# A change to a kernel

A Trainium2 kernel in raw Bass. Each change is traced through the code before it is run; then its result is given, and at the end why.

## The inputs

From the reference program:

~~~python
D_MODEL = 1024
BATCH = 1
SEQ = 1024
DEPTH = 1
MEM_LEN = 256
SB_HEADS = 8
SB_HEAD_DIM = D_MODEL // 16
SB_WIDTH = SB_HEADS * SB_HEAD_DIM
SB_BLOCK = 128
RET_HEADS = 4
RET_QK_DIM = D_MODEL // 8
RET_V_DIM = 2 * RET_QK_DIM
RET_QK_WIDTH = RET_HEADS * RET_QK_DIM
RET_V_WIDTH = RET_HEADS * RET_V_DIM
RET_CHUNK = 128
ROPE_BASE = 10000.0
N_BRANCHES = 2
OFF_SB_Q = 0
OFF_SB_K = OFF_SB_Q + SB_WIDTH
OFF_SB_V = OFF_SB_K + SB_WIDTH
OFF_RET_Q = OFF_SB_V + SB_WIDTH
OFF_RET_K = OFF_RET_Q + RET_QK_WIDTH
OFF_RET_V = OFF_RET_K + RET_QK_WIDTH
OFF_RET_G = OFF_RET_V + RET_V_WIDTH
OFF_GATE = OFF_RET_G + RET_V_WIDTH
IN_WIDTH = OFF_GATE + N_BRANCHES * D_MODEL
MEM_HEADS = 4
MEM_HEAD_DIM = D_MODEL // MEM_HEADS
FFN_HIDDEN = -(-8 * D_MODEL // (3 * 256)) * 256
DN_ALPHA = (2.0 * DEPTH) ** 0.25
DN_BETA = (8.0 * DEPTH) ** -0.25
LN_EPS = 1e-5
kernel_name = "hybrid_stickbreak_retention_deepnorm"
_drawn_inputs = setup_inputs
def setup_inputs(seed: int = 0) -> dict:
    key = jax.random.key(seed)
    ks = jax.random.split(key, 24)
    nrm = lambda k, shape: jax.random.normal(k, shape, jnp.float32)
    def dense(k, fan_in, fan_out, scale=1.0):
        return nrm(k, (DEPTH, fan_in, fan_out)) * (fan_in ** -0.5) * scale
    gain = lambda k: 1.0 + 0.02 * nrm(k, (DEPTH, D_MODEL))
    bias = lambda k, n: 0.02 * nrm(k, (DEPTH, n))
    col_scale = jnp.concatenate([
        jnp.ones((OFF_SB_V,), jnp.float32),
        jnp.full((SB_WIDTH,), DN_BETA, jnp.float32),
        jnp.ones((2 * RET_QK_WIDTH,), jnp.float32),
        jnp.full((RET_V_WIDTH,), DN_BETA, jnp.float32),
        jnp.ones((RET_V_WIDTH + N_BRANCHES * D_MODEL,), jnp.float32)])
    mem_kv_scale = jnp.concatenate([jnp.ones((D_MODEL,), jnp.float32),
                                    jnp.full((D_MODEL,), DN_BETA, jnp.float32)])
    return {
        "x": nrm(ks[0], (BATCH, SEQ, D_MODEL)),
        "mem": nrm(ks[1], (BATCH, MEM_LEN, D_MODEL)),
        "w_in": dense(ks[2], D_MODEL, IN_WIDTH) * col_scale,
        "b_gate": bias(ks[3], N_BRANCHES * D_MODEL),
        "w_sb_o": dense(ks[4], SB_WIDTH, D_MODEL),
        "w_ret_o": dense(ks[5], RET_V_WIDTH, D_MODEL),
        "w_mix_o": dense(ks[6], D_MODEL, D_MODEL, DN_BETA),
        "ln1_g": gain(ks[7]),
        "ln1_b": bias(ks[8], D_MODEL),
        "w_mem_q": dense(ks[9], D_MODEL, D_MODEL),
        "w_mem_kv": dense(ks[10], D_MODEL, 2 * D_MODEL) * mem_kv_scale,
        "w_mem_o": dense(ks[11], D_MODEL, D_MODEL, DN_BETA),
        "ln2_g": gain(ks[12]),
        "ln2_b": bias(ks[13], D_MODEL),
        "w_ffn_in": dense(ks[14], D_MODEL, 2 * FFN_HIDDEN, DN_BETA),
        "w_ffn_out": dense(ks[15], FFN_HIDDEN, D_MODEL, DN_BETA),
        "ln3_g": gain(ks[16]),
        "ln3_b": bias(ks[17], D_MODEL),
    }
def setup_inputs(seed=0):
    import zlib
    import numpy as np
    out = dict(_drawn_inputs(seed))
    spreads = {}
    factors = {'b_gate': 38.346,
     'ln1_g': 7.769,
     'ln1_b': 8.092,
     'ln2_g': 7.929,
     'ln2_b': 7.542,
     'ln3_g': 8.162,
     'ln3_b': 8.212}
    for name, (base, spread) in spreads.items():
        noise = np.random.default_rng([zlib.crc32(name.encode()), seed]).standard_normal(out[name].shape)
        drawn = base * np.exp(spread * noise) if base else spread * noise
        out[name] = __import__('jax').numpy.asarray(drawn.astype(out[name].dtype))
    for name, factor in factors.items():
        out[name] = (out[name] * factor).astype(out[name].dtype)
    return out
~~~

## The kernel

This version passes the check below. Parts that the changes do not touch are left out, as marked.

~~~python
from contextlib import ExitStack
import numpy as np
import concourse.bass as bass
from concourse import mybir
ALU = mybir.AluOpType
ACT = mybir.ActivationFunctionType
F32 = mybir.dt.float32
F32R = mybir.dt.float32r
AX_X = mybir.AxisListType.X
P = 128
D = 1024
SEQ = 1024
HALF = 512
KT = D // P
MEM = 256
SB_HEADS, SB_DIM = 8, 64
SB_PAIRS = SB_HEADS // 2
SB_WIDTH = SB_HEADS * SB_DIM
RET_HEADS, RET_QK, RET_V = 4, 128, 256
RET_WIDTH = RET_HEADS * RET_V
MEM_HEADS, MEM_DIM = 4, 256
FFN = 2816
FFN_TILES = FFN // P
FFN_PARTS = (8, 7, 7)
ALPHA = 2.0 ** 0.25
EPS = 1e-5
QT = SEQ // P
MASKED = -1e30
BLK_SB_Q, BLK_SB_K, BLK_SB_V = 0, 4, 8
BLK_RET_Q, BLK_RET_K, BLK_RET_V, BLK_RET_G = 12, 16, 20, 28
BLK_GATE_SB, BLK_GATE_RET = 36, 44
CH_RET, CH_GRET, CH_SB, CH_GSB, CH_MIX, CH_MEM, CH_MO, CH_FFN = 0, 24, 40, 56, 64, 72, 96, 104
U_RET, U_GRET, U_SB, U_GSB, U_MIX, U_MEM, U_MO, U_FFN = 0, 40, 56, 136, 148, 156, 180, 188
RU, SU, GU, XU = 10, 20, 6, 6
def f32(ap):
    return ap.bitcast(F32)
def layer_program(nc, xT, memT, stream8, stream7, params, rope, consts, outT):
    ctx = ExitStack()
    with ctx:
        def sem(name):
            return ctx.enter_context(nc.semaphore(name))
        def sb(stack, name, shape, dt=F32):
            return stack.enter_context(nc.sbuf_tensor(name, shape, dt))
        x_hi = sb(ctx, "x_hi", [P, KT, SEQ], F32R)
        x_lo = sb(ctx, "x_lo", [P, KT, SEQ], F32R)
        acc = sb(ctx, "acc", [P, KT, SEQ])
        w_raw = sb(ctx, "w_raw", [P, 2, D])
        w_hi = [sb(ctx, f"w_hi{s}", [P, D], F32R) for s in range(2)]
        w_lo = [sb(ctx, f"w_lo{s}", [P, D], F32R) for s in range(2)]
        par = sb(ctx, "par", [P, 64])
        one = sb(ctx, "one", [P, 1])
        ident = sb(ctx, "ident", [P, P])
# ... lines 53 to 93 left out
                silu_h = sb(s2, "silu_h", [P, SEQ])
                hidden = sb(s2, "hidden", [P, SEQ])
        with ExitStack() as st:
            mem_raw = sb(st, "mem_raw", [P, KT, MEM])
            mem_hi, mem_lo = sb(st, "mem_hi", [P, KT, MEM], F32R), sb(st, "mem_lo", [P, KT, MEM], F32R)
            y_out = None
            with ExitStack() as s2:
                ln_mean2, ln_rstd = sb(s2, "ln_mean2", [P, SEQ]), sb(s2, "ln_rstd", [P, SEQ])
                ln_t = sb(s2, "ln_t", [P, 2, SEQ])
                ln_x = sb(s2, "ln_x", [P, 2, SEQ])
                y_out = sb(s2, "y_out", [P, KT, SEQ])
            with ExitStack() as s2:
                mk_hi, mk_lo = sb(s2, "mk_hi", [P, 2, MEM], F32R), sb(s2, "mk_lo", [P, 2, MEM], F32R)
                mv_T = sb(s2, "mv_T", [P, 2, MEM])
                mv_hi, mv_lo = sb(s2, "mv_hi", [P, 2, MEM_DIM], F32R), sb(s2, "mv_lo", [P, 2, MEM_DIM], F32R)
                mq_hi, mq_lo = sb(s2, "mq_hi", [P, 2, SEQ], F32R), sb(s2, "mq_lo", [P, 2, SEQ], F32R)
                prob = sb(s2, "prob", [P, 4, MEM])
                pT_hi, pT_lo = sb(s2, "pT_hi", [P, 2, HALF], F32R), sb(s2, "pT_lo", [P, 2, HALF], F32R)
                neg_max, row_sum, inv_sum = (sb(s2, n, [P, 4]) for n in ("neg_max", "row_sum", "inv_sum"))
        unit = ctx.enter_context(nc.psum_tensor("unit", [P, 2, SEQ], F32))
        aux = ctx.enter_context(nc.psum_tensor("aux", [P, 4, HALF], F32))
        w_loaded = [sem(f"w_loaded{s}") for s in range(2)]
        w_hi_done, w_split, chunk_started = sem("w_hi_done"), sem("w_split"), sem("chunk_started")
# ... lines 117 to 120 left out
        unit_ready = sem("unit_ready")
        unit_drained = [sem(f"unit_drained{s}") for s in range(2)]
# ... lines 123 to 139 left out
        mem_loaded, mem_hi_done, mem_split = sem("mem_loaded"), sem("mem_hi_done"), sem("mem_split")
        mkq_hi, s_ready, max_ready, neg_ready, exp_done, inv_ready, prob_ready = (
            sem(n) for n in ("mkq_hi", "s_ready", "max_ready", "neg_ready", "exp_done", "inv_ready", "prob_ready"))
        turn_ready, turn_hi, turn_split = sem("turn_ready"), sem("turn_hi"), sem("turn_split")
        silu_read, hid_hi, hid_lo = sem("silu_read"), sem("hid_hi"), sem("hid_lo")
        y_ready, out_stored = sem("y_ready"), sem("out_stored")
# ... lines 146 to 152 left out
        n1, n2, n3 = Norm("n1"), Norm("n2"), Norm("n3")
# ... lines 154 to 177 left out
        def _(pool):
            def split(chunk, count, width):
                with pool.Fori(0, count // 2) as i:
                    for s in range(2):
                        c = i * 2 + (chunk + s)
                        pool.wait_ge(w_loaded[s], i * 16 + (chunk // 2 + 1) * 16)
                        pool.wait_ge(chunk_started, c)
                        pool.tensor_tensor(w_hi[s][:, 0:width], w_raw[:, s, 0:width], one[:].to_broadcast([P, width]),
                                           ALU.mult).then_inc(w_hi_done, 1)
                        pool.wait_ge(w_hi_done, c + 1)
                        pool.tensor_tensor(w_lo[s][:, 0:width], w_raw[:, s, 0:width], f32(w_hi[s][:, 0:width]),
                                           ALU.subtract).then_inc(w_split, 1)
            pool.memset(one[:], 1.0).then_inc(one_ready, 1)
            pool.wait_ge(one_ready, 1)
            for s in range(2):
                pool.wait_ge(w_loaded[s], 16)
                pool.tensor_tensor(w_hi[s][:], w_raw[:, s, :], one[:].to_broadcast([P, D]), ALU.mult
                                   ).then_inc(w_hi_done, 1)
                pool.wait_ge(w_hi_done, s + 1)
                pool.tensor_tensor(w_lo[s][:], w_raw[:, s, :], f32(w_hi[s][:]), ALU.subtract).then_inc(w_split, 1)
            split(2, 140, 8 * P)
            split(142, 8, 7 * P)
            split(150, 14, 8 * P)
            split(164, 8, 7 * P)
        @block.tensor
        def _(pe):
            def triple(out, l_hi, l_lo, r_hi, r_lo, start, stop):
                pe.matmul(out, l_hi, r_lo, start=start, stop=False, skip_group_check=True)
                pe.matmul(out, l_hi, r_hi, start=False, stop=False, skip_group_check=True)
                return pe.matmul(out, l_lo, r_hi, start=False, stop=stop, skip_group_check=True)
            def free_unit(first, per, i, k):
                pe.wait_ge(unit_drained[k % 2], i * (per // 2) + (first // 2 + k // 2))
                return unit[:, k % 2, :]
            def project(chunk, s, outs, hi, lo, kts=KT, w0=0, arrived=None, mid=None):
                pe.wait_ge(w_split, chunk + 1)
                last = None
# ... lines 214 to 230 left out
            def halves(u):
                return [(u[:, h * HALF:(h + 1) * HALF], slice(h * HALF, (h + 1) * HALF)) for h in range(2)]
# ... lines 233 to 256 left out
                def values(t):
                    hf, kb, q0, n = ret_tile(t)
                    u = unit[:, (7 + hf) % 2, :]
                    if kb == 0:
                        free_unit(U_RET, RU, h, 7 + hf)
                    pe.wait_ge(rp_split, h * 12 + (t + 1))
                    last_kb = 3 if hf == 0 else 7
                    for e in range(2):
                        c0 = e * HALF + q0 - hf * HALF
                        x = triple(u[:, c0:c0 + n], rv_hi[:, kb, e * P:(e + 1) * P], rv_lo[:, kb, e * P:(e + 1) * P],
                                   rp_hi[:, t % 2, 0:n], rp_lo[:, t % 2, 0:n], kb == 0, kb == last_kb)
                    if kb == last_kb:
                        x.then_inc(unit_ready, 1)
# ... lines 270 to 297 left out
                    def sbu(k):
                        return free_unit(U_SB + SU * pp, 2 * SU, i, k)
# ... lines 300 to 381 left out
            def residual(m, chunk, first, kts, arrived, stats):
                def sums(count, half, n0, n7):
                    pe.wait_ge(m.stat_split, count)
                    for b, (hi, lo) in enumerate(((st_hi, st_lo), (sqr_hi, sqr_lo))):
                        pe.matmul(aux[:, 2 * b + half, :], ln_ones[:], lo[:], start=n0, stop=False,
                                  skip_group_check=True)
                        x = pe.matmul(aux[:, 2 * b + half, :], ln_ones[:], hi[:], start=False, stop=n7,
                                      skip_group_check=True)
                    x.then_inc(m.sums_taken, 1)
                def body(i, is_first):
                    for j in range(2):
                        mid = None
                        if stats and (j or not is_first):
                            def mid(j=j):
                                sums(i * 4 + (1 if j else -1), 0, bool(is_first and j), False)
                        u = free_unit(first, 2, i, j)
                        last = project(i * 2 + (chunk + j), j, halves(u), a_hi, a_lo, kts=kts, arrived=arrived, mid=mid)
                        last.then_inc(unit_ready, 1)
                        if mid:
                            sums(i * 4 + (2 if j else 0), 1, bool(is_first and j), False)
                if not stats:
                    with pe.Fori(0, 4) as i:
                        body(i, False)
                    return
                body(0, True)
                with pe.Fori(1, 4) as i:
                    body(i, False)
                sums(15, 0, False, True)
                sums(16, 1, False, True)
            residual(n1, CH_MIX, U_MIX, KT, n1.a_split, True)
            with pe.Fori(0, MEM_HEADS) as h:
                pe.wait_ge(mem_split, KT)
                for k in range(2):
                    u = free_unit(U_MEM, XU, h, k)
                    for j in range(2):
                        c = 2 * k + j
                        last = project(h * 6 + (CH_MEM + c), c % 2, [(u[:, j * HALF:j * HALF + MEM], slice(0, MEM))],
                                       mem_hi, mem_lo)
                    last.then_inc(unit_ready, 1)
                u = free_unit(U_MEM, XU, h, 2)
                project(h * 6 + (CH_MEM + 4), 0, halves(u), x_hi, x_lo, arrived=n1.done).then_inc(unit_ready, 1)
                pe.wait_ge(unit_drained[1], h * 3 + (U_MEM // 2 + 1))
                pe.wait_ge(turn_split, h * 3)
                for dt in range(2):
                    for mt in range(2):
                        t = pe.transpose(aux[:, 2 + mt, dt * P:(dt + 1) * P], mv_T[:, dt, mt * P:(mt + 1) * P], ident[:])
                t.then_inc(turn_ready, 1)
                u = free_unit(U_MEM, XU, h, 3)
                project(h * 6 + (CH_MEM + 5), 1, halves(u), x_hi, x_lo).then_inc(unit_ready, 1)
                def scores(hf):
                    pe.wait_ge(exp_done, h * 2 + hf)
                    for tt in range(4):
                        tok = slice((hf * 4 + tt) * P, (hf * 4 + tt + 1) * P)
                        out = aux[:, tt // 2, tt % 2 * MEM:(tt % 2 + 1) * MEM]
                        for dt in range(2):
                            x = triple(out, mq_hi[:, dt, tok], mq_lo[:, dt, tok], mk_hi[:, dt, :], mk_lo[:, dt, :],
                                       dt == 0, dt == 1)
                    x.then_inc(s_ready, 1)
                def turn_p(hf):
                    pe.wait_ge(prob_ready, h * 2 + (hf + 1))
                    pe.wait_ge(turn_split, h * 3 + (hf + 1))
                    for tt in range(4):
                        for mt in range(2):
                            x = pe.transpose(aux[:, 2 + mt, tt * P:(tt + 1) * P], prob[:, tt, mt * P:(mt + 1) * P],
                                             ident[:])
                    x.then_inc(turn_ready, 1)
                def values(hf):
                    u = free_unit(U_MEM, XU, h, 4 + hf)
                    pe.wait_ge(turn_split, h * 3 + (hf + 2))
                    for dt in range(2):
                        for mt in range(2):
                            x = triple(u[:, dt * HALF:(dt + 1) * HALF], mv_hi[:, mt, dt * P:(dt + 1) * P],
                                       mv_lo[:, mt, dt * P:(dt + 1) * P], pT_hi[:, mt, :], pT_lo[:, mt, :],
                                       mt == 0, mt == 1)
                    x.then_inc(unit_ready, 1)
                pe.wait_ge(unit_drained[0], h * 3 + (U_MEM // 2 + 2))
                pe.wait_ge(unit_drained[1], h * 3 + (U_MEM // 2 + 2))
                scores(0)
                scores(1)
                turn_p(0)
                values(0)
                turn_p(1)
                values(1)
            residual(n2, CH_MO, U_MO, KT, n2.a_split, True)
            chunk, first, tiles = CH_FFN, U_FFN, 0
            for part, kts in enumerate(FFN_PARTS):
                with pe.Fori(0, kts) as j:
                    for g in range(2):
                        u = free_unit(first, 2, j, g)
                        project(j * 2 + (chunk + g), g, halves(u), x_hi, x_lo,
                                arrived=n2.done if part == 0 and g == 0 else None).then_inc(unit_ready, 1)
                chunk, first, tiles = chunk + 2 * kts, first + 2 * kts, tiles + kts
                pe.wait_ge(hid_lo, tiles)
# ... lines 475 to 477 left out
        def _(act):
# ... lines 479 to 486 left out
                def ready(k):
                    act.wait_ge(unit_ready, h * RU + (U_RET + k + 1))
# ... lines 489 to 515 left out
                def deviation(hf):
                    act.wait_ge(norm_ready, h * 2 + (hf + 1))
                    act.wait_ge(r_rstd_ready, h * 2 + hf)
                    act.activation(r_mean2[:], aux[:, 2, :], ACT.Square).then_inc(r_mean_sq, 1)
                    act.wait_ge(r_var, h * 2 + (hf + 1))
                    act.activation(r_mean2[:], r_rstd[:], ACT.Sqrt).then_inc(r_std, 1)
# ... lines 522 to 551 left out
                    def ready(k):
                        act.wait_ge(unit_ready, i * (2 * SU) + (U_SB + SU * pp + k + 1))
# ... lines 554 to 568 left out
                    def store(s):
                        qt, hd, n = stick_step(s)
                        two = qt // 2
                        act.wait_ge(sbo_ready, count(4, two + 1))
                        for hd in range(2):
                            act.activation(sb_out[hd * SB_DIM:(hd + 1) * SB_DIM, bass.ds(i * 2 + pp, 1),
                                                  two * 2 * P:(two + 1) * 2 * P].rearrange("p a t -> p (a t)"),
                                           aux[0:SB_DIM, 2, hd * 2 * P:(hd + 1) * 2 * P], ACT.Copy
                                           ).then_inc(sbo_stored, 1)
# ... lines 578 to 605 left out
            def split_a(m, before, value):
                for k in range(KT):
                    act.wait_ge(before, value(k))
                    act.activation(a_hi[:, k, :], acc[:, k, :], ACT.Copy).then_inc(m.a_hi, 1)
            def statistics(m, first, by_drain):
                with act.Fori(0, KT // 2) as i:
                    for j in range(2):
                        if by_drain:
                            act.wait_ge(unit_drained[j], i + (first // 2 + 1))
                        else:
                            act.wait_ge(m.summed, i * 2 + (j + 1))
                        for hf in range(2):
                            r = acc[:, bass.ds(i * 2 + j, 1), hf * HALF:(hf + 1) * HALF].rearrange("p a t -> p (a t)")
                            act.wait_ge(m.sums_taken, i * 4 + (2 * j + hf))
                            act.activation(st_hi[:], r, ACT.Copy).then_inc(m.stat_hi, 1)
                            act.activation(sqr[:], r, ACT.Square).then_inc(m.stat_sq, 1)
            def deviation_ln(m):
                act.wait_ge(m.sums_taken, 2 * KT)
                act.activation(ln_mean2[:], aux[:, 0:2, :].rearrange("p b t -> p (b t)"), ACT.Square
                               ).then_inc(m.mean_sq, 1)
                act.wait_ge(m.var, 1)
                act.activation(ln_mean2[:], ln_rstd[:], ACT.Sqrt).then_inc(m.std, 1)
            def layer_norm(m, which):
                for k in range(KT):
                    g, b = par[:, 16 * which + k:16 * which + k + 1], par[:, 16 * which + 8 + k:16 * which + 9 + k]
                    act.wait_ge(m.scaled, k + 1)
                    if which == 2:
                        act.activation(y_out[:, k, :], ln_t[:, k % 2, :], ACT.Identity, scale=g, bias=b
                                       ).then_inc(y_ready, 1)
                        continue
                    if k >= 2:
                        act.wait_ge(m.done, k - 1)
                    act.activation(ln_x[:, k % 2, :], ln_t[:, k % 2, :], ACT.Identity, scale=g, bias=b
                                   ).then_inc(m.affine, 1)
                    act.wait_ge(m.affine, k + 1)
                    act.activation(x_hi[:, k, :], ln_x[:, k % 2, :], ACT.Copy).then_inc(m.hi, 1)
            split_a(n1, branch_summed, lambda k: k + 1)
            statistics(n1, U_MIX, False)
            act.wait_ge(n1.sums_taken, 2 * KT)
            act.dma_start(mem_raw[:], memT.rearrange("(a p) t -> p a t", p=P)).then_inc(mem_loaded, 16)
            deviation_ln(n1)
            act.wait_ge(mem_loaded, 16)
            for k in range(0, KT, 4):
                act.activation(mem_hi[:, k:k + 4, :], mem_raw[:, k:k + 4, :], ACT.Copy).then_inc(mem_hi_done, 4)
            layer_norm(n1, 0)
            with act.Fori(0, MEM_HEADS) as h:
                def ready(k):
                    act.wait_ge(unit_ready, h * XU + (U_MEM + k + 1))
                def mem_unit(s):
                    return unit[:, s, :].rearrange("p (a t) -> p a t", a=2)[:, :, 0:MEM]
                ready(0)
                act.activation(mk_hi[:], mem_unit(0), ACT.Copy, scale=MEM_DIM ** -0.5).then_inc(mkq_hi, 1)
                ready(1)
                act.activation(mv_T[:], mem_unit(1), ACT.Copy).then_inc(unit_drained[1], 1)
                ready(2)
                act.activation(mq_hi[:, 0, :], unit[:, 0, :], ACT.Copy).then_inc(mkq_hi, 1)
                act.wait_ge(turn_ready, h * 3 + 1)
                act.activation(mv_hi[:], aux[:, 2:4, 0:MEM_DIM], ACT.Copy).then_inc(turn_hi, 1)
                ready(3)
                act.activation(mq_hi[:, 1, :], unit[:, 1, :], ACT.Copy).then_inc(mkq_hi, 1)
                def exponent(hf):
                    act.wait_ge(neg_ready, h * 2 + (hf + 1))
                    act.wait_ge(turn_ready, h * 3 + (hf + 1))
                    for tt in range(4):
                        x = act.activation(prob[:, tt, :], aux[:, tt // 2, tt % 2 * MEM:(tt % 2 + 1) * MEM], ACT.Exp,
                                           bias=neg_max[:, tt:tt + 1], accum_out=row_sum[:, tt:tt + 1])
                    x.then_inc(exp_done, 1)
                def split_p(hf):
                    act.wait_ge(turn_ready, h * 3 + (hf + 2))
                    if hf:
                        ready(4)
                    act.activation(pT_hi[:], aux[:, 2:4, :], ACT.Copy).then_inc(turn_hi, 1)
                def store(hf):
                    ready(4 + hf)
                    act.activation(acc[:, bass.ds(h * 2, 2), hf * HALF:(hf + 1) * HALF],
                                   unit[:, hf, :].rearrange("p (a t) -> p a t", a=2), ACT.Copy
                                   ).then_inc(unit_drained[hf], 1)
                exponent(0)
                split_p(0)
                exponent(1)
                store(0)
                split_p(1)
                store(1)
            split_a(n2, unit_drained[1], lambda k: U_MO // 2)
            statistics(n2, U_MO, False)
            deviation_ln(n2)
            layer_norm(n2, 1)
            first, tiles = U_FFN, 0
            for part, kts in enumerate(FFN_PARTS):
                with act.Fori(0, kts) as j:
                    act.wait_ge(unit_ready, j * 2 + (first + 1))
                    act.activation(silu_h[:], unit[:, 0, :], ACT.Silu).then_inc(unit_drained[0], 1)
                    act.wait_ge(unit_drained[1], j + (first // 2 + 1))
# ... lines 699 to 705 left out
        def _(dve):
# ... lines 707 to 715 left out
                def ready(k):
                    dve.wait_ge(unit_ready, h * RU + (U_RET + k + 1))
# ... lines 718 to 854 left out
            def split_a(m):
                for k in range(KT):
                    dve.wait_ge(m.a_hi, k + 1)
                    dve.tensor_tensor(a_lo[:, k, :], acc[:, k, :], f32(a_hi[:, k, :]), ALU.subtract
                                      ).then_inc(m.a_split, 1)
            def residual(m, first, add_x, stats):
                with dve.Fori(0, 4) as i:
                    for j in range(2):
# ... lines 863 to 877 left out
                        for hf in range(2):
# ... lines 879 to 881 left out
                            dve.tensor_copy(sqr_hi[:], sqr[:]).then_inc(m.sqr_hi, 1)
                            dve.wait_ge(m.sqr_hi, c)
                            dve.tensor_tensor(sqr_lo[:], sqr[:], f32(sqr_hi[:]), ALU.subtract).then_inc(m.stat_split, 1)
            def deviation(m):
                dve.wait_ge(m.mean_sq, 1)
                dve.scalar_tensor_tensor(out=ln_rstd[:], in0=aux[:, 2:4, :].rearrange("p b t -> p (b t)"), scalar=EPS,
                                         in1=ln_mean2[:], op0=ALU.add, op1=ALU.subtract).then_inc(m.var, 1)
                dve.wait_ge(m.std, 1)
                dve.reciprocal(ln_rstd[:], ln_mean2[:]).then_inc(m.rstd, 1)
                dve.wait_ge(m.rstd, 1)
            def layer_norm(m, last):
                for k in range(KT + 1):
                    if k < KT:
                        t = ln_t[:, k % 2, :]
                        if k >= 2:
                            dve.wait_ge(y_ready if last else m.affine, k - 1)
                        dve.tensor_tensor(t, acc[:, k, :], aux[:, 0:2, :].rearrange("p b t -> p (b t)"), ALU.subtract
                                          ).then_inc(m.centered, 1)
                        dve.wait_ge(m.centered, k + 1)
                        dve.tensor_tensor(t, t, ln_rstd[:], ALU.mult).then_inc(m.scaled, 1)
                    if k and not last:
                        dve.wait_ge(m.hi, k)
                        dve.tensor_tensor(x_lo[:, k - 1, :], ln_x[:, (k - 1) % 2, :], f32(x_hi[:, k - 1, :]),
                                          ALU.subtract).then_inc(m.done, 1)
            split_a(n1)
            residual(n1, U_MIX, True, True)
            deviation(n1)
            for k in range(0, KT, 4):
                dve.wait_ge(mem_hi_done, k + 4)
                dve.tensor_tensor(mem_lo[:, k:k + 4, :], mem_raw[:, k:k + 4, :], f32(mem_hi[:, k:k + 4, :]),
                                  ALU.subtract).then_inc(mem_split, 4)
            layer_norm(n1, False)
            with dve.Fori(0, MEM_HEADS) as h:
                dve.wait_ge(mkq_hi, h * 3 + 1)
                dve.scalar_tensor_tensor(out=mk_lo[:], in0=unit[:, 0, :].rearrange("p (a t) -> p a t", a=2)[:, :, 0:MEM],
                                         scalar=MEM_DIM ** -0.5, in1=f32(mk_hi[:]), op0=ALU.mult, op1=ALU.subtract
                                         ).then_inc(unit_drained[0], 1)
                dve.wait_ge(mkq_hi, h * 3 + 2)
                dve.tensor_tensor(mq_lo[:, 0, :], unit[:, 0, :], f32(mq_hi[:, 0, :]), ALU.subtract
                                  ).then_inc(unit_drained[0], 1)
                dve.wait_ge(turn_hi, h * 3 + 1)
                dve.tensor_tensor(mv_lo[:], aux[:, 2:4, 0:MEM_DIM], f32(mv_hi[:]), ALU.subtract).then_inc(turn_split, 1)
                dve.wait_ge(mkq_hi, h * 3 + 3)
                dve.tensor_tensor(mq_lo[:, 1, :], unit[:, 1, :], f32(mq_hi[:, 1, :]), ALU.subtract
                                  ).then_inc(unit_drained[1], 1)
                def maxima(hf):
                    m = h * 2 + (hf + 1)
                    dve.wait_ge(s_ready, m)
                    dve.tensor_reduce(neg_max[:], aux[:, 0:2, :].rearrange("p b (t m) -> p (b t) m", m=MEM), AX_X, ALU.max
                                      ).then_inc(max_ready, 1)
                    dve.wait_ge(max_ready, m)
                    dve.tensor_scalar(neg_max[:], neg_max[:], -1.0, None, ALU.mult).then_inc(neg_ready, 1)
                def probabilities(hf):
                    m = h * 2 + (hf + 1)
                    dve.wait_ge(exp_done, m)
                    dve.reciprocal(inv_sum[:], row_sum[:]).then_inc(inv_ready, 1)
                    dve.wait_ge(inv_ready, m)
                    for tt in range(4):
                        x = dve.tensor_scalar(prob[:, tt, :], prob[:, tt, :], inv_sum[:, tt:tt + 1], None, ALU.mult)
                    x.then_inc(prob_ready, 1)
                def split_p(hf):
                    dve.wait_ge(turn_hi, h * 3 + (hf + 2))
                    dve.tensor_tensor(pT_lo[:], aux[:, 2:4, :], f32(pT_hi[:]), ALU.subtract).then_inc(turn_split, 1)
                maxima(0)
                probabilities(0)
                maxima(1)
                split_p(0)
                probabilities(1)
                split_p(1)
            split_a(n2)
            residual(n2, U_MO, True, True)
            deviation(n2)
            layer_norm(n2, False)
            first, tiles = U_FFN, 0
            for part, kts in enumerate(FFN_PARTS):
                with dve.Fori(0, kts) as j:
                    dve.wait_ge(unit_ready, j * 2 + (first + 2))
                    dve.wait_ge(unit_drained[0], j + (first // 2 + 1))
                    dve.wait_ge(hid_lo, j + tiles)
                    dve.tensor_tensor(hidden[:], unit[:, 1, :], silu_h[:], ALU.mult).then_inc(unit_drained[1], 1)
                    dve.wait_ge(hid_hi, j + (tiles + 1))
                    dve.tensor_tensor(a_lo[:, bass.ds(j, 1), :].rearrange("p a t -> p (a t)"), hidden[:],
# ... lines 964 to 971 left out
    hf, kb = (0, t) if t < 4 else (1, t - 4)
    q0 = max(hf * HALF, kb * P)
    return hf, kb, q0, (hf + 1) * HALF - q0
def stick_step(s):
    return s // 2, s % 2, (s // 2 + 1) * P
# ... lines 977 to 1024 left out
def kernel(x, mem, w_in, b_gate, w_sb_o, w_ret_o, w_mix_o, ln1_g, ln1_b, w_mem_q, w_mem_kv, w_mem_o, ln2_g, ln2_b,
# ... lines 1026 to 1043 left out
    args = [nc.dram_tensor(n, a.shape, mybir.dt.from_np(a.dtype), kind="ExternalInput").ap() for n, a in arrays.items()]
    args.append(nc.dram_tensor("outT", (D, SEQ), F32, kind="ExternalOutput").ap())
# ... lines 1046 to 1049 left out
~~~

## The check

Each version is built for the chip and then run in the instruction-level simulator with its race detector on. The run must end, and the outputs must be finite and agree with the reference within bounds. A version can fail by a data race, a semaphore race, a deadlock, NaN or inf, wrong values, a read of memory that it has not written, or a refusal by the build. The simulator fills memory that was never written with NaN and refuses most reads of bytes that still belong to an earlier tile.

## Change 1, to the kernel above

~~~diff
--- before.py
+++ after.py
@@ -94,22 +94,24 @@
                 silu_h = sb(s2, "silu_h", [P, SEQ])
                 hidden = sb(s2, "hidden", [P, SEQ])
         with ExitStack() as st:
+            y_out = sb(st, "y_out", [P, KT, SEQ])
+        with ExitStack() as st:
             mem_raw = sb(st, "mem_raw", [P, KT, MEM])
             mem_hi, mem_lo = sb(st, "mem_hi", [P, KT, MEM], F32R), sb(st, "mem_lo", [P, KT, MEM], F32R)
-            y_out = None
+            mk_hi, mk_lo = sb(st, "mk_hi", [P, 2, MEM], F32R), sb(st, "mk_lo", [P, 2, MEM], F32R)
+            mv_T = sb(st, "mv_T", [P, 2, MEM])
+            mv_hi, mv_lo = sb(st, "mv_hi", [P, 2, MEM_DIM], F32R), sb(st, "mv_lo", [P, 2, MEM_DIM], F32R)
             with ExitStack() as s2:
                 ln_mean2, ln_rstd = sb(s2, "ln_mean2", [P, SEQ]), sb(s2, "ln_rstd", [P, SEQ])
                 ln_t = sb(s2, "ln_t", [P, 2, SEQ])
                 ln_x = sb(s2, "ln_x", [P, 2, SEQ])
-                y_out = sb(s2, "y_out", [P, KT, SEQ])
             with ExitStack() as s2:
-                mk_hi, mk_lo = sb(s2, "mk_hi", [P, 2, MEM], F32R), sb(s2, "mk_lo", [P, 2, MEM], F32R)
-                mv_T = sb(s2, "mv_T", [P, 2, MEM])
-                mv_hi, mv_lo = sb(s2, "mv_hi", [P, 2, MEM_DIM], F32R), sb(s2, "mv_lo", [P, 2, MEM_DIM], F32R)
                 mq_hi, mq_lo = sb(s2, "mq_hi", [P, 2, SEQ], F32R), sb(s2, "mq_lo", [P, 2, SEQ], F32R)
-                prob = sb(s2, "prob", [P, 4, MEM])
-                pT_hi, pT_lo = sb(s2, "pT_hi", [P, 2, HALF], F32R), sb(s2, "pT_lo", [P, 2, HALF], F32R)
-                neg_max, row_sum, inv_sum = (sb(s2, n, [P, 4]) for n in ("neg_max", "row_sum", "inv_sum"))
+                prob = [sb(s2, f"prob{hf}", [P, 4, MEM]) for hf in range(2)]
+                pT_hi = [sb(s2, f"pT_hi{hf}", [P, 2, HALF], F32R) for hf in range(2)]
+                pT_lo = [sb(s2, f"pT_lo{hf}", [P, 2, HALF], F32R) for hf in range(2)]
+                neg_max, row_sum, inv_sum = ([sb(s2, f"{n}{hf}", [P, 4]) for hf in range(2)]
+                                             for n in ("neg_max", "row_sum", "inv_sum"))
         unit = ctx.enter_context(nc.psum_tensor("unit", [P, 2, SEQ], F32))
         aux = ctx.enter_context(nc.psum_tensor("aux", [P, 4, HALF], F32))
         w_loaded = [sem(f"w_loaded{s}") for s in range(2)]
@@ -195,7 +197,28 @@
                                    ).then_inc(w_hi_done, 1)
                 pool.wait_ge(w_hi_done, s + 1)
                 pool.tensor_tensor(w_lo[s][:], w_raw[:, s, :], f32(w_hi[s][:]), ALU.subtract).then_inc(w_split, 1)
-            split(2, 140, 8 * P)
+            def single(c):
+                s = c % 2
+                pool.wait_ge(w_loaded[s], (c // 2 + 1) * 16)
+                pool.wait_ge(chunk_started, c)
+                pool.tensor_tensor(w_hi[s][:], w_raw[:, s, :], one[:].to_broadcast([P, D]), ALU.mult
+                                   ).then_inc(w_hi_done, 1)
+                pool.wait_ge(w_hi_done, c + 1)
+                pool.tensor_tensor(w_lo[s][:], w_raw[:, s, :], f32(w_hi[s][:]), ALU.subtract).then_inc(w_split, 1)
+            def normed_lo(m):
+                for k in range(KT):
+                    pool.wait_ge(m.hi, k + 1)
+                    pool.tensor_tensor(x_lo[:, k, :], ln_x[:, k % 2, :], f32(x_hi[:, k, :]), ALU.subtract
+                                       ).then_inc(m.done, 1)
+            split(2, CH_MEM + 2, 8 * P)
+            single(CH_MEM + 4)
+            normed_lo(n1)
+            single(CH_MEM + 5)
+            split(CH_MEM + 6, CH_FFN - CH_MEM - 6, 8 * P)
+            single(CH_FFN)
+            normed_lo(n2)
+            single(CH_FFN + 1)
+            split(CH_FFN + 2, 142 - CH_FFN - 2, 8 * P)
             split(142, 8, 7 * P)
             split(150, 14, 8 * P)
             split(164, 8, 7 * P)
@@ -409,59 +432,77 @@
                 sums(15, 0, False, True)
                 sums(16, 1, False, True)
             residual(n1, CH_MIX, U_MIX, KT, n1.a_split, True)
-            with pe.Fori(0, MEM_HEADS) as h:
-                pe.wait_ge(mem_split, KT)
-                for k in range(2):
-                    u = free_unit(U_MEM, XU, h, k)
-                    for j in range(2):
-                        c = 2 * k + j
-                        last = project(h * 6 + (CH_MEM + c), c % 2, [(u[:, j * HALF:j * HALF + MEM], slice(0, MEM))],
-                                       mem_hi, mem_lo)
-                    last.then_inc(unit_ready, 1)
-                u = free_unit(U_MEM, XU, h, 2)
-                project(h * 6 + (CH_MEM + 4), 0, halves(u), x_hi, x_lo, arrived=n1.done).then_inc(unit_ready, 1)
-                pe.wait_ge(unit_drained[1], h * 3 + (U_MEM // 2 + 1))
-                pe.wait_ge(turn_split, h * 3)
+            def mem_chunk(h, c, u, j):
+                return project(h * 6 + (CH_MEM + c), c % 2, [(u[:, j * HALF:j * HALF + MEM], slice(0, MEM))],
+                               mem_hi, mem_lo)
+            def mem_queries(h, c, u, arrived=None):
+                project(h * 6 + (CH_MEM + c), c % 2, halves(u), x_hi, x_lo, arrived=arrived).then_inc(unit_ready, 1)
+            def turn_mem_v():
                 for dt in range(2):
                     for mt in range(2):
-                        t = pe.transpose(aux[:, 2 + mt, dt * P:(dt + 1) * P], mv_T[:, dt, mt * P:(mt + 1) * P], ident[:])
+                        t = pe.transpose(aux[:, mt, dt * P:(dt + 1) * P], mv_T[:, dt, mt * P:(mt + 1) * P], ident[:])
                 t.then_inc(turn_ready, 1)
-                u = free_unit(U_MEM, XU, h, 3)
-                project(h * 6 + (CH_MEM + 5), 1, halves(u), x_hi, x_lo).then_inc(unit_ready, 1)
+            def mem_head(h, more):
+                base = U_MEM + 4
                 def scores(hf):
-                    pe.wait_ge(exp_done, h * 2 + hf)
                     for tt in range(4):
                         tok = slice((hf * 4 + tt) * P, (hf * 4 + tt + 1) * P)
-                        out = aux[:, tt // 2, tt % 2 * MEM:(tt % 2 + 1) * MEM]
+                        out = aux[:, 2 * hf + tt // 2, tt % 2 * MEM:(tt % 2 + 1) * MEM]
                         for dt in range(2):
                             x = triple(out, mq_hi[:, dt, tok], mq_lo[:, dt, tok], mk_hi[:, dt, :], mk_lo[:, dt, :],
                                        dt == 0, dt == 1)
                     x.then_inc(s_ready, 1)
                 def turn_p(hf):
                     pe.wait_ge(prob_ready, h * 2 + (hf + 1))
-                    pe.wait_ge(turn_split, h * 3 + (hf + 1))
                     for tt in range(4):
                         for mt in range(2):
-                            x = pe.transpose(aux[:, 2 + mt, tt * P:(tt + 1) * P], prob[:, tt, mt * P:(mt + 1) * P],
-                                             ident[:])
+                            x = pe.transpose(aux[:, 2 * hf + mt, tt * P:(tt + 1) * P],
+                                             prob[hf][:, tt, mt * P:(mt + 1) * P], ident[:])
                     x.then_inc(turn_ready, 1)
-                def values(hf):
-                    u = free_unit(U_MEM, XU, h, 4 + hf)
+                def values(hf, k):
+                    u = free_unit(base, XU, h, k)
                     pe.wait_ge(turn_split, h * 3 + (hf + 2))
                     for dt in range(2):
                         for mt in range(2):
                             x = triple(u[:, dt * HALF:(dt + 1) * HALF], mv_hi[:, mt, dt * P:(dt + 1) * P],
-                                       mv_lo[:, mt, dt * P:(dt + 1) * P], pT_hi[:, mt, :], pT_lo[:, mt, :],
+                                       mv_lo[:, mt, dt * P:(dt + 1) * P], pT_hi[hf][:, mt, :], pT_lo[hf][:, mt, :],
                                        mt == 0, mt == 1)
                     x.then_inc(unit_ready, 1)
+                if more:
+                    u = free_unit(base, XU, h, 0)
+                    mem_chunk(h + 1, 0, u, 0)
                 pe.wait_ge(unit_drained[0], h * 3 + (U_MEM // 2 + 2))
                 pe.wait_ge(unit_drained[1], h * 3 + (U_MEM // 2 + 2))
+                pe.wait_ge(turn_split, h * 3 + 1)
                 scores(0)
                 scores(1)
+                if more:
+                    mem_chunk(h + 1, 1, u, 1).then_inc(unit_ready, 1)
                 turn_p(0)
-                values(0)
+                if more:
+                    u = free_unit(base, XU, h, 2)
+                    mem_chunk(h + 1, 2, u, 0)
                 turn_p(1)
-                values(1)
+                values(0, 1 if more else 0)
+                if more:
+                    mem_chunk(h + 1, 3, u, 1).then_inc(unit_ready, 1)
+                values(1, 3 if more else 1)
+                if more:
+                    mem_queries(h + 1, 4, free_unit(base, XU, h, 4))
+                    turn_mem_v()
+                    mem_queries(h + 1, 5, free_unit(base, XU, h, 5))
+            pe.wait_ge(mem_split, KT)
+            for k in range(2):
+                u = free_unit(U_MEM, XU, 0, k)
+                mem_chunk(0, 2 * k, u, 0)
+                mem_chunk(0, 2 * k + 1, u, 1).then_inc(unit_ready, 1)
+            mem_queries(0, 4, free_unit(U_MEM, XU, 0, 2), n1.done)
+            pe.wait_ge(unit_drained[1], U_MEM // 2 + 1)
+            turn_mem_v()
+            mem_queries(0, 5, free_unit(U_MEM, XU, 0, 3))
+            with pe.Fori(0, MEM_HEADS - 1) as h:
+                mem_head(h, True)
+            mem_head(MEM_HEADS - 1, False)
             residual(n2, CH_MO, U_MO, KT, n2.a_split, True)
             chunk, first, tiles = CH_FFN, U_FFN, 0
             for part, kts in enumerate(FFN_PARTS):
@@ -625,8 +666,10 @@
                                ).then_inc(m.mean_sq, 1)
                 act.wait_ge(m.var, 1)
                 act.activation(ln_mean2[:], ln_rstd[:], ACT.Sqrt).then_inc(m.std, 1)
-            def layer_norm(m, which):
+            def layer_norm(m, which, between=None):
                 for k in range(KT):
+                    if between and k in between:
+                        between[k]()
                     g, b = par[:, 16 * which + k:16 * which + k + 1], par[:, 16 * which + 8 + k:16 * which + 9 + k]
                     act.wait_ge(m.scaled, k + 1)
                     if which == 2:
@@ -641,51 +684,62 @@
                     act.activation(x_hi[:, k, :], ln_x[:, k % 2, :], ACT.Copy).then_inc(m.hi, 1)
             split_a(n1, branch_summed, lambda k: k + 1)
             statistics(n1, U_MIX, False)
-            act.wait_ge(n1.sums_taken, 2 * KT)
+            act.wait_ge(unit_ready, U_MIX + KT)
             act.dma_start(mem_raw[:], memT.rearrange("(a p) t -> p a t", p=P)).then_inc(mem_loaded, 16)
             deviation_ln(n1)
             act.wait_ge(mem_loaded, 16)
             for k in range(0, KT, 4):
                 act.activation(mem_hi[:, k:k + 4, :], mem_raw[:, k:k + 4, :], ACT.Copy).then_inc(mem_hi_done, 4)
-            layer_norm(n1, 0)
-            with act.Fori(0, MEM_HEADS) as h:
-                def ready(k):
-                    act.wait_ge(unit_ready, h * XU + (U_MEM + k + 1))
-                def mem_unit(s):
-                    return unit[:, s, :].rearrange("p (a t) -> p a t", a=2)[:, :, 0:MEM]
-                ready(0)
+            def mem_unit(s):
+                return unit[:, s, :].rearrange("p (a t) -> p a t", a=2)[:, :, 0:MEM]
+            def keys(h, k):
+                act.wait_ge(unit_ready, h * XU + k)
                 act.activation(mk_hi[:], mem_unit(0), ACT.Copy, scale=MEM_DIM ** -0.5).then_inc(mkq_hi, 1)
-                ready(1)
-                act.activation(mv_T[:], mem_unit(1), ACT.Copy).then_inc(unit_drained[1], 1)
-                ready(2)
+            def mem_values(h, k, s):
+                act.wait_ge(unit_ready, h * XU + k)
+                act.activation(mv_T[:], mem_unit(s), ACT.Copy).then_inc(unit_drained[s], 1)
+            def queries_and_v(h, k):
+                act.wait_ge(unit_ready, h * XU + k)
                 act.activation(mq_hi[:, 0, :], unit[:, 0, :], ACT.Copy).then_inc(mkq_hi, 1)
-                act.wait_ge(turn_ready, h * 3 + 1)
-                act.activation(mv_hi[:], aux[:, 2:4, 0:MEM_DIM], ACT.Copy).then_inc(turn_hi, 1)
-                ready(3)
+                act.wait_ge(turn_ready, h * 3 + (1 if k == U_MEM + 3 else 4))
+                act.activation(mv_hi[:], aux[:, 0:2, 0:MEM_DIM], ACT.Copy).then_inc(turn_hi, 1)
+                act.wait_ge(unit_ready, h * XU + (k + 1))
                 act.activation(mq_hi[:, 1, :], unit[:, 1, :], ACT.Copy).then_inc(mkq_hi, 1)
+            def mem_head(h, more):
+                base = U_MEM + 5
                 def exponent(hf):
                     act.wait_ge(neg_ready, h * 2 + (hf + 1))
-                    act.wait_ge(turn_ready, h * 3 + (hf + 1))
                     for tt in range(4):
-                        x = act.activation(prob[:, tt, :], aux[:, tt // 2, tt % 2 * MEM:(tt % 2 + 1) * MEM], ACT.Exp,
-                                           bias=neg_max[:, tt:tt + 1], accum_out=row_sum[:, tt:tt + 1])
+                        x = act.activation(prob[hf][:, tt, :], aux[:, 2 * hf + tt // 2, tt % 2 * MEM:(tt % 2 + 1) * MEM],
+                                           ACT.Exp, bias=neg_max[hf][:, tt:tt + 1],
+                                           accum_out=row_sum[hf][:, tt:tt + 1])
                     x.then_inc(exp_done, 1)
                 def split_p(hf):
                     act.wait_ge(turn_ready, h * 3 + (hf + 2))
-                    if hf:
-                        ready(4)
-                    act.activation(pT_hi[:], aux[:, 2:4, :], ACT.Copy).then_inc(turn_hi, 1)
-                def store(hf):
-                    ready(4 + hf)
-                    act.activation(acc[:, bass.ds(h * 2, 2), hf * HALF:(hf + 1) * HALF],
-                                   unit[:, hf, :].rearrange("p (a t) -> p a t", a=2), ACT.Copy
-                                   ).then_inc(unit_drained[hf], 1)
+                    act.activation(pT_hi[hf][:], aux[:, 2 * hf:2 * hf + 2, :], ACT.Copy).then_inc(turn_hi, 1)
+                def store(hf, k):
+                    act.wait_ge(unit_ready, h * XU + (base + k))
+                    r = acc[:, bass.ds(h * 2, 2), hf * HALF:(hf + 1) * HALF] if more else \
+                        acc[:, 2 * h:2 * h + 2, hf * HALF:(hf + 1) * HALF]
+                    act.activation(r, unit[:, k % 2, :].rearrange("p (a t) -> p a t", a=2), ACT.Copy
+                                   ).then_inc(unit_drained[k % 2], 1)
                 exponent(0)
+                exponent(1)
+                if more:
+                    keys(h, base)
                 split_p(0)
-                exponent(1)
-                store(0)
                 split_p(1)
-                store(1)
+                store(0, 1 if more else 0)
+                if more:
+                    mem_values(h, base + 2, 0)
+                store(1, 3 if more else 1)
+                if more:
+                    queries_and_v(h, base + 4)
+            layer_norm(n1, 0, {3: lambda: keys(0, U_MEM + 1), 6: lambda: mem_values(0, U_MEM + 2, 1)})
+            queries_and_v(0, U_MEM + 3)
+            with act.Fori(0, MEM_HEADS - 1) as h:
+                mem_head(h, True)
+            mem_head(MEM_HEADS - 1, False)
             split_a(n2, unit_drained[1], lambda k: U_MO // 2)
             statistics(n2, U_MO, False)
             deviation_ln(n2)
@@ -882,27 +936,28 @@
                             dve.tensor_copy(sqr_hi[:], sqr[:]).then_inc(m.sqr_hi, 1)
                             dve.wait_ge(m.sqr_hi, c)
                             dve.tensor_tensor(sqr_lo[:], sqr[:], f32(sqr_hi[:]), ALU.subtract).then_inc(m.stat_split, 1)
+            def center(m, k):
+                dve.tensor_tensor(ln_t[:, k % 2, :], acc[:, k, :], aux[:, 0:2, :].rearrange("p b t -> p (b t)"),
+                                  ALU.subtract).then_inc(m.centered, 1)
             def deviation(m):
                 dve.wait_ge(m.mean_sq, 1)
                 dve.scalar_tensor_tensor(out=ln_rstd[:], in0=aux[:, 2:4, :].rearrange("p b t -> p (b t)"), scalar=EPS,
                                          in1=ln_mean2[:], op0=ALU.add, op1=ALU.subtract).then_inc(m.var, 1)
+                center(m, 0)
+                center(m, 1)
                 dve.wait_ge(m.std, 1)
                 dve.reciprocal(ln_rstd[:], ln_mean2[:]).then_inc(m.rstd, 1)
                 dve.wait_ge(m.rstd, 1)
-            def layer_norm(m, last):
-                for k in range(KT + 1):
-                    if k < KT:
-                        t = ln_t[:, k % 2, :]
-                        if k >= 2:
-                            dve.wait_ge(y_ready if last else m.affine, k - 1)
-                        dve.tensor_tensor(t, acc[:, k, :], aux[:, 0:2, :].rearrange("p b t -> p (b t)"), ALU.subtract
-                                          ).then_inc(m.centered, 1)
-                        dve.wait_ge(m.centered, k + 1)
-                        dve.tensor_tensor(t, t, ln_rstd[:], ALU.mult).then_inc(m.scaled, 1)
-                    if k and not last:
-                        dve.wait_ge(m.hi, k)
-                        dve.tensor_tensor(x_lo[:, k - 1, :], ln_x[:, (k - 1) % 2, :], f32(x_hi[:, k - 1, :]),
-                                          ALU.subtract).then_inc(m.done, 1)
+            def layer_norm(m, last, between=None):
+                for k in range(KT):
+                    if between and k in between:
+                        between[k]()
+                    t = ln_t[:, k % 2, :]
+                    if k >= 2:
+                        dve.wait_ge(y_ready if last else m.affine, k - 1)
+                        center(m, k)
+                    dve.wait_ge(m.centered, k + 1)
+                    dve.tensor_tensor(t, t, ln_rstd[:], ALU.mult).then_inc(m.scaled, 1)
             split_a(n1)
             residual(n1, U_MIX, True, True)
             deviation(n1)
@@ -910,44 +965,56 @@
                 dve.wait_ge(mem_hi_done, k + 4)
                 dve.tensor_tensor(mem_lo[:, k:k + 4, :], mem_raw[:, k:k + 4, :], f32(mem_hi[:, k:k + 4, :]),
                                   ALU.subtract).then_inc(mem_split, 4)
-            layer_norm(n1, False)
-            with dve.Fori(0, MEM_HEADS) as h:
+            def keys(h):
                 dve.wait_ge(mkq_hi, h * 3 + 1)
                 dve.scalar_tensor_tensor(out=mk_lo[:], in0=unit[:, 0, :].rearrange("p (a t) -> p a t", a=2)[:, :, 0:MEM],
                                          scalar=MEM_DIM ** -0.5, in1=f32(mk_hi[:]), op0=ALU.mult, op1=ALU.subtract
                                          ).then_inc(unit_drained[0], 1)
+            def queries_and_v(h):
                 dve.wait_ge(mkq_hi, h * 3 + 2)
                 dve.tensor_tensor(mq_lo[:, 0, :], unit[:, 0, :], f32(mq_hi[:, 0, :]), ALU.subtract
                                   ).then_inc(unit_drained[0], 1)
                 dve.wait_ge(turn_hi, h * 3 + 1)
-                dve.tensor_tensor(mv_lo[:], aux[:, 2:4, 0:MEM_DIM], f32(mv_hi[:]), ALU.subtract).then_inc(turn_split, 1)
+                dve.tensor_tensor(mv_lo[:], aux[:, 0:2, 0:MEM_DIM], f32(mv_hi[:]), ALU.subtract).then_inc(turn_split, 1)
                 dve.wait_ge(mkq_hi, h * 3 + 3)
                 dve.tensor_tensor(mq_lo[:, 1, :], unit[:, 1, :], f32(mq_hi[:, 1, :]), ALU.subtract
                                   ).then_inc(unit_drained[1], 1)
+            def mem_head(h, more):
                 def maxima(hf):
                     m = h * 2 + (hf + 1)
                     dve.wait_ge(s_ready, m)
-                    dve.tensor_reduce(neg_max[:], aux[:, 0:2, :].rearrange("p b (t m) -> p (b t) m", m=MEM), AX_X, ALU.max
-                                      ).then_inc(max_ready, 1)
+                    dve.tensor_reduce(neg_max[hf][:], aux[:, 2 * hf:2 * hf + 2, :].rearrange("p b (t m) -> p (b t) m", m=MEM),
+                                      AX_X, ALU.max).then_inc(max_ready, 1)
                     dve.wait_ge(max_ready, m)
-                    dve.tensor_scalar(neg_max[:], neg_max[:], -1.0, None, ALU.mult).then_inc(neg_ready, 1)
+                    dve.tensor_scalar(neg_max[hf][:], neg_max[hf][:], -1.0, None, ALU.mult).then_inc(neg_ready, 1)
                 def probabilities(hf):
                     m = h * 2 + (hf + 1)
                     dve.wait_ge(exp_done, m)
-                    dve.reciprocal(inv_sum[:], row_sum[:]).then_inc(inv_ready, 1)
+                    dve.reciprocal(inv_sum[hf][:], row_sum[hf][:]).then_inc(inv_ready, 1)
                     dve.wait_ge(inv_ready, m)
                     for tt in range(4):
-                        x = dve.tensor_scalar(prob[:, tt, :], prob[:, tt, :], inv_sum[:, tt:tt + 1], None, ALU.mult)
+                        x = dve.tensor_scalar(prob[hf][:, tt, :], prob[hf][:, tt, :], inv_sum[hf][:, tt:tt + 1], None,
+                                              ALU.mult)
                     x.then_inc(prob_ready, 1)
                 def split_p(hf):
                     dve.wait_ge(turn_hi, h * 3 + (hf + 2))
-                    dve.tensor_tensor(pT_lo[:], aux[:, 2:4, :], f32(pT_hi[:]), ALU.subtract).then_inc(turn_split, 1)
+                    dve.tensor_tensor(pT_lo[hf][:], aux[:, 2 * hf:2 * hf + 2, :], f32(pT_hi[hf][:]), ALU.subtract
+                                      ).then_inc(turn_split, 1)
                 maxima(0)
+                maxima(1)
                 probabilities(0)
-                maxima(1)
+                if more:
+                    keys(h + 1)
+                probabilities(1)
                 split_p(0)
-                probabilities(1)
                 split_p(1)
+                if more:
+                    queries_and_v(h + 1)
+            layer_norm(n1, False, {4: lambda: keys(0)})
+            queries_and_v(0)
+            with dve.Fori(0, MEM_HEADS - 1) as h:
+                mem_head(h, True)
+            mem_head(MEM_HEADS - 1, False)
             split_a(n2)
             residual(n2, U_MO, True, True)
             deviation(n2)
~~~

### Trace

1. Hunks in order.
- Allocation: `y_out` gets its own scope at the region base. `mk_*` and `mv_*` move below the `ln_*` buffers. `prob`, `pT_*`, `neg_max`, `row_sum` and `inv_sum` become pairs.
- Pool: `single` and `normed_lo` are added and the 140-chunk split is divided. Pool writes `x_lo` and increments `m.done`.
- PE: head loop pipelined. Touches the `unit` slots, `aux` banks 0-3, `turn_*`, `s_ready`, and chunks 72-95.
- ACT: `mem_raw` DMA waits on `unit_ready` 156. `keys`, `mem_values` and `queries_and_v` are split out and partly placed in `layer_norm`.
- DVE: `center` runs early, `x_lo` is removed, and the heads are rearranged.

2. SBUF offsets from the region base. `mem_raw`, `mem_hi` and `mem_lo` take 0-24 KiB. `mk_hi`/`mk_lo` take 24-28, `mv_T` 28-30, `mv_hi` 30-32, `mv_lo` 32-34. The `ln_*` buffers follow: `ln_mean2` 34-38, `ln_rstd` 38-42, `ln_t` 42-50, `ln_x` 50-58. `y_out` takes 0-32. Does it overlap live LN data? No, `ln_*` begins at 34. The memory buffers under it are dead by n3. The head scope ends near 74 KiB, where the old scope with `y_out` ended at 80, so space shrinks.

3. Aliases between head buffers and LN. `mq_hi` lies on `ln_mean2`/`ln_rstd`, and ACT writes it only after `m.scaled` 8. `mq_lo` lies on `ln_t`, and DVE writes it after `mkq_hi` 2, which ACT raises after its last affine. `prob[0]` and `prob[1]` lie on `ln_x`, which Pool now reads. Can `exponent(0)` overwrite it early? It needs `neg_ready`, then `s_ready`, and PE has passed `arrived=n1.done`. Project's wait is partly hidden, but the argument is kept from the old call. `mk_hi` and `mv_T`, written inside `layer_norm`, touch no LN bytes.

4. `mem_raw` DMA. The wait falls from all sums to `unit_ready` >= `U_MIX + KT` = 156, the last mix projection. If the bytes were `a_hi`, PE has read them by then. If they held the statistics operands, sum 16 could still be reading. The allocation of those buffers is left out, so this stays a risk and is not a finding.

5. Pool chunk cover. `split(2, 74)` gives 2..75, then 76, 77, `split(78, 26)` to 103, 104, 105, and `split(106, 36)` to 141. All counts are even and start even, and the next split is at 142. `single(76)` waits `chunk_started` 76, so chunk 75 has started. That chunk needs `mem_split` and a free slot 1, both available before normalisation. Then `normed_lo(n1)` runs. PE chunk 76 needs `w_split` 77, already given, and `n1.done`. `single(77)` follows chunk 76's start. For n2, 104 waits on chunk 103, the last MO chunk. No cycle.

6. ACT inside `layer_norm`. At k=2 it waits `m.done` 1, and Pool reaches that after chunk 75 starts. At k=3 `keys(0, 157)` needs chunks 72 and 73. At k=6 `mem_values` needs 158, chunks 74 and 75. DVE at k=4 waits `mkq_hi` 1. ACT gives it after `scaled` 3, already raised by DVE. Closed.

7. `ln_x` reuse: `act.wait_ge(m.done, k - 1)` covers Pool's read of k-2. `x_lo` writes follow `m.hi`, which follows DVE's earlier residual reads. Pool's operands are all SBUF, and each Q7 core works on its own partitions. Do later DVE reads of `x_lo` see Pool's writes? They come behind PE units issued after `n1.done` or `n2.done`.

8. `unit` counts, PE. Prologue units 156-159 bring `unit_ready` to 160. At h=0, keys give 161, values(0) 162, memory values 163, values(1) 164, queries 165 and 166. ACT waits 161, 162, 163, 164, 165, 166 with base `U_MEM + 5`. At h=1 everything shifts by 6. After three trips it is 178. The last head gives 179 and 180, and ACT waits 18+161=179 and 180, equal to `U_MO`.

9. Drains. `unit_drained[0]` is 80 after the prologue (keys 79, queries 80), then keys 81, `mem_values(…, 0)` 82, queries 83. Slot 1 goes 79, 80, then stores 81 and 82, queries 83. PE needs 80+k//2 before k=0..5, so 80, 80, 81, 81, 82, 82. At h=3 it needs 89 in both slots, and the stores bring 90 = `U_MO // 2`. Increments from ACT and DVE alternate through a PE unit, so no two are unordered.

10. `turn_ready` runs v=1, p0=2, p1=3, next v=4. ACT waits 1 in the prologue, 2 and 3 in `split_p`, and 4 for k=165. `turn_split` matches: scores wait 3h+1, values wait 3h+2 and 3h+3. `mkq_hi` runs 1,2,3 then 4,5,6, as `keys(h + 1)` expects.

11. `aux` banks. Does `turn_mem_v` overwrite the mean? It follows `n1.done` 8, so all centring is complete. `scores(0)` writes banks 0-1 after `turn_split` 3h+1, so `mv_lo` has been taken. `scores(1)` writes banks 2-3 after the previous p1 split. `turn_p(0)` follows `prob_ready`, so `exponent(0)` and `maxima(0)` are finished. While ACT reads banks 0-1, DVE `maxima(1)` reads banks 2-3. The Trainium skill's PSUM page makes two engines in one bank and quadrant a collision, and none arises here. Score groups sharing a bank finish one before the next starts.

12. Single buffers across heads. `mk_hi` is rewritten after `unit_ready` 161, which PE raises behind both scores. `mv_T` is rewritten after ACT saw the earlier v transpose, and PE reads it after `unit_drained[0]` 82. `mv_hi` is rewritten after 165, behind values(1). `mq_*` follow 165 and 166. `prob[hf]` and `pT_*[hf]` are reused only after PE moved past their readers. First trip, middle trip and the integer last head agree.

13. Order at h=0 for a deadlock. PE passes scores and 161, then waits on prob 0. ACT does both exponents and then keys. DVE does maxima 0 and 1, prob 0, keys, prob 1. PE's k=2 needs 81 from those DVE keys, whose ACT half needs 161 only. `split_p(0)` on ACT needs `turn_p(0)`, already issued, and DVE's comes after prob 1. No cycle.

14. `center` early: after `m.var` it reads `aux` 0-1, following ACT's `mean_sq`. The Sqrt reads only `ln_rstd`. `centered` reaches 2, then k+1 per trip, and the multiply waits for it. For n3, `y_ready` guards k>=2 as before, and `a_hi` under `y_out` is no longer read.

15. Weighing: every printed count and reuse closes. The riskiest new access is the earlier `mem_raw` DMA, closed by `act.wait_ge(unit_ready, U_MIX + KT)` provided its bytes held `a_*` data. Next is Pool's `ln_x` read against `prob`, closed by `arrived=n1.done`. The forecast is a pass, with the hidden allocation as the main doubt.

Verdict before the run: it passes the check (chance of passing: 82 in 100).

### Result

The version passed the check.

## Why change 1 passed

A near version failed with a data race:

~~~text
RaceCondition: Single-core race (core 0)
WRITE(mv_T) without proper synchronization with prior op READ(ln_rstd) which is DVE instruction #601, but this WRITE is only synchronized with DVE instructions through #599.
Prior Instruction I-7004 : DVE TensorTensor wait:S[n1_centered]>=7 out=[dt.float32@ln_t_set:[[2048, 128], [1, 1024]]] in=[dt.float32@ln_t_set:[[2048, 128], [1, 1024]], dt.float32@ln_rstd_set:[[1024, 128], [1, 1024]]] op=AluOpType.mult  update:S[n1_scaled]++1
[cut]
~~~

From that version to this one:

~~~diff
--- before.py
+++ after.py
@@ -95,16 +95,16 @@
                 hidden = sb(s2, "hidden", [P, SEQ])
         with ExitStack() as st:
+            y_out = sb(st, "y_out", [P, KT, SEQ])
+        with ExitStack() as st:
             mem_raw = sb(st, "mem_raw", [P, KT, MEM])
             mem_hi, mem_lo = sb(st, "mem_hi", [P, KT, MEM], F32R), sb(st, "mem_lo", [P, KT, MEM], F32R)
-            y_out = None
+            mk_hi, mk_lo = sb(st, "mk_hi", [P, 2, MEM], F32R), sb(st, "mk_lo", [P, 2, MEM], F32R)
+            mv_T = sb(st, "mv_T", [P, 2, MEM])
+            mv_hi, mv_lo = sb(st, "mv_hi", [P, 2, MEM_DIM], F32R), sb(st, "mv_lo", [P, 2, MEM_DIM], F32R)
             with ExitStack() as s2:
                 ln_mean2, ln_rstd = sb(s2, "ln_mean2", [P, SEQ]), sb(s2, "ln_rstd", [P, SEQ])
                 ln_t = sb(s2, "ln_t", [P, 2, SEQ])
                 ln_x = sb(s2, "ln_x", [P, 2, SEQ])
-                y_out = sb(s2, "y_out", [P, KT, SEQ])
             with ExitStack() as s2:
-                mk_hi, mk_lo = sb(s2, "mk_hi", [P, 2, MEM], F32R), sb(s2, "mk_lo", [P, 2, MEM], F32R)
-                mv_T = sb(s2, "mv_T", [P, 2, MEM])
-                mv_hi, mv_lo = sb(s2, "mv_hi", [P, 2, MEM_DIM], F32R), sb(s2, "mv_lo", [P, 2, MEM_DIM], F32R)
                 mq_hi, mq_lo = sb(s2, "mq_hi", [P, 2, SEQ], F32R), sb(s2, "mq_lo", [P, 2, SEQ], F32R)
                 prob = [sb(s2, f"prob{hf}", [P, 4, MEM]) for hf in range(2)]
@@ -215,6 +215,8 @@
             normed_lo(n1)
             single(CH_MEM + 5)
-            split(CH_MEM + 6, CH_FFN + 2 - CH_MEM - 6, 8 * P)
+            split(CH_MEM + 6, CH_FFN - CH_MEM - 6, 8 * P)
+            single(CH_FFN)
             normed_lo(n2)
+            single(CH_FFN + 1)
             split(CH_FFN + 2, 142 - CH_FFN - 2, 8 * P)
             split(142, 8, 7 * P)
~~~

The change moves `keys(0, U_MEM + 1)` and `mem_values(0, U_MEM + 2, 1)` into `layer_norm`, so head buffers are written while the norm's scratch is still being read. What keeps this right is allocation: `mk_hi`, `mk_lo`, `mv_T`, `mv_hi` and `mv_lo` come from `st`, at 24 to 34 KiB from the scope's base, and `ln_mean2` begins at 34.

In the near version these tensors stood in the second `s2`, over the first. `mv_T` lay at 28 to 30 KiB and `ln_rstd` at 28 to 32. Before k=6 ACT has waited only for `m.scaled` 6. The message names `WRITE(mv_T)` against `READ(ln_rstd)` in the multiply that waits `S[n1_centered]>=7`, which is DVE's k=6 multiply. It is DVE instruction #601, and the write is ordered only through #599. No wait covers that read. The repair adds none there; it makes the bytes disjoint, which removes the pair. The second hunk, which moves chunks 104 and 105 on Pool out of the split and around `normed_lo(n2)`, does not touch the buffers or the wait in the message.

`y_out` gets its own scope over 0 to 32 KiB, below `ln_mean2`, and the memory operands there are dead by the third norm.

The rule comes from the message: a write must be ordered after earlier reads of the same bytes, whatever the tensor is called. The aliasing comes from the nested `ExitStack` scopes in the code.

The trace in hindsight. The forecast was right. The offsets of step 2 decided it, with step 3's "`mk_hi` and `mv_T`, written inside `layer_norm`, touch no LN bytes": `mv_T` ends at 30 KiB and `ln_mean2` starts at 34. The near run shows that this placement carries the case, though step 15 ranks the `mem_raw` DMA and Pool's `ln_x` read above it.
Recounted: unit values 161 to 166, then 178 to 180; drains 80 to 83, then 89 and 90; chunks 2 to 75, 78 to 103 and 106 to 141.
Step 4 rested on left-out allocations, and so did step 14's remark on `a_hi` under `y_out`. The pass settles both for the checker; nothing here was run on a chip.

To carry over. When work of the next phase is moved into a phase still running, compute the byte offsets of both scopes' buffers and check each early write against the last read of what lies beneath it. Semaphores on the written tensor's own data do not order readers of its alias, unless they are raised behind those reads, as `mkq_hi` 2 is in step 3.
